# A change to a kernel

A Trainium2 kernel in raw Bass. Each change is traced through the code before it is run; then its result is given, and at the end why.

## The inputs

From the reference program:

~~~python
D_MODEL = 1024
BATCH = 1
SEQ = 512
DEPTH = 2
HEAD_DIM = 64
PLE_DIM = 256
GRID_W = 64
ROPE_THETA = 10000.0
RMS_EPS = 1e-6
D_FF = 2816
A_HEADS = 12
A_KV_HEADS = 4
A_GROUP = A_HEADS // A_KV_HEADS
A_RADIUS = 128
B_PAIRS = ((128, 1), (512, 4), (2048, 16))
B_SLOTS = 4
B_HEADS = B_SLOTS * len(B_PAIRS)
C_HEADS = D_MODEL // HEAD_DIM
NA_KH = 8
NA_KW = 16
A_Q = A_HEADS * HEAD_DIM
A_KV = A_KV_HEADS * HEAD_DIM
B_W = B_HEADS * HEAD_DIM
AB_IN = A_Q + 2 * A_KV + 3 * B_W
AB_OUT = A_Q + B_SLOTS * HEAD_DIM
C_IN = 3 * C_HEADS * HEAD_DIM
C_OUT = C_HEADS * HEAD_DIM
N_EVEN = (DEPTH + 1) // 2
N_ODD = DEPTH // 2
NEG_INF = -1e30
DEPTH_2 = 1
EPS = 1e-6
D_MIX = D_MODEL
HG_HEADS = 4
HG_DK = 128
HG_DV = 128
HG_WIDTH = HG_HEADS * HG_DV
HG_CHUNK = 64
NSA_HEADS = 8
NSA_KV_GROUPS = 2
NSA_HD = 64
NSA_WIDTH = NSA_HEADS * NSA_HD
NSA_KV = NSA_KV_GROUPS * NSA_HD
CMP_BLOCK = 32
CMP_STRIDE = 16
CMP_HIDDEN = 256
SEL_BLOCK = 64
N_SEL = 16
WINDOW = 512
Q_BLOCK = 128
TOP_K = 8
def setup_inputs(seed=0):
    out = dict(first_inputs(seed))
    for name, value in second_inputs(seed + 1).items():
        if name != "x":
            out[name + "_2"] = value
    return out
def setup_inputs(seed=0):
    import zlib
    import numpy as np
    out = dict(_drawn_inputs(seed))
    spreads = {}
    factors = {'sink_a': 56.32,
     'norm1_g_2': 2.969,
     'hg_norm_g_2': 16.467,
     'cmp_pos_k_2': 8.0,
     'cmp_b1_k_2': 60.97,
     'cmp_pos_v_2': 14.085,
     'cmp_b1_v_2': 64.0,
     'final_g_2': 7.93,
     'norm2_g_2': 4.7,
     'router_bias_2': 3.366}
    for name, (base, spread) in spreads.items():
        noise = np.random.default_rng([zlib.crc32(name.encode()), seed]).standard_normal(out[name].shape)
        drawn = base * np.exp(spread * noise) if base else spread * noise
        out[name] = __import__('jax').numpy.asarray(drawn.astype(out[name].dtype))
    for name, factor in factors.items():
        out[name] = (out[name] * factor).astype(out[name].dtype)
    return out
~~~

## The kernel

This version passes the check below. Parts that the changes do not touch are left out, as marked.

~~~python
from contextlib import ExitStack, contextmanager
import numpy as np
import concourse.bass as bass
from concourse import mybir
ALU = mybir.AluOpType
ACT = mybir.ActivationFunctionType
AX = mybir.AxisListType
F32 = mybir.dt.float32
F32R = mybir.dt.float32r
I32 = mybir.dt.int32
P = 128
T = 512
TT = T // P
D = 1024
KD = D // P
# ... lines 16 to 22 left out
N_EXP = 64
EXP_H = 256
TOP_K = 8
MAX_BLOCKS = T * TOP_K // P + N_EXP
# ... lines 27 to 68 left out
        self.eng, self.sem, self.n, self.turn = eng, sem, 0, None
# ... lines 70 to 85 left out
def block_kernel(nc, dr, out, stop_at=None):
    with ExitStack() as ctx:
        def sb(name, n):
            return ctx.enter_context(nc.sbuf_tensor(name, [P, n], F32))
        def sem(name):
            return ctx.enter_context(nc.semaphore(name))
# ... lines 92 to 102 left out
        big = sb("big", 16384)
# ... lines 104 to 106 left out
        mask = sb("mask", 3072)
# ... lines 108 to 113 left out
        std = sb("std", T)
# ... lines 115 to 117 left out
        small = sb("small", 512)
        cols = sb("cols", NCOL)
        mod = sb("mod", 64)
        ps_t = ctx.enter_context(nc.psum_tensor("ps", [P, 8 * T], F32))
# ... lines 122 to 126 left out
        sq, sil, tmp = tiles(sq_buf[:, :], T), tiles(sil_buf[:, :], T), tiles(tmp_buf[:, :], T)
        ps = tiles(ps_t[:, :], T)
# ... lines 129 to 268 left out
        mx = small[:, 0:8]
        negm = small[:, 8:16]
        den = small[:, 16:24]
        es = small[:, 24:26]
        fac = small[:, 32:40]
        rden = small[:, 40:48]
        p_in, p_upper, p_parted = sem("p_in"), sem("p_upper"), sem("p_parted")
        hg = {n: sem(f"hg_{n}") for n in ("mask_in", "sig", "ln_in", "ln", "diff", "e", "ql", "kl", "qk", "mul", "pv",
                                          "ex", "kx", "x_ps", "x_sb", "o_sq", "o_sum", "o_std", "o_out", "lbe")}
        cm = {n: sem(f"cm_{n}") for n in ("blk", "g1", "th", "hid", "kv")}
        rt = {n: sem(f"rt_{n}") for n in ("lg", "sig")}
        moe = {n: sem(f"moe_{n}") for n in ("sil", "hid", "dn", "sh")}
        tab = {n: sem(f"tab_{n}") for n in (
            "const_in",
# ... lines 283 to 288 left out
            "in",
            "blocks", "blocks_out", "row_in", "ready")}
        gathered = [sem(f"gathered{s}") for s in range(2)]
        raw_in = [[sem(f"raw_in{s}{j}") for j in range(3)] for s in range(2)]
# ... lines 293 to 309 stand in the diff
        raw_hi = [hid_buf[:, 2 * j * RAW:(2 * j + 1) * RAW] for j in range(3)]
        raw_lo = [hid_buf[:, (2 * j + 1) * RAW:(2 * j + 2) * RAW] for j in range(3)]
        xg = [sq_buf[:, :], tmp_buf[:, :]]
        xgt_hi, xgt_lo = ([tiles(b[:, s * D:(s + 1) * D], P) for s in range(2)] for b in (w_hi_buf, w_lo_buf))
        o_sb = [stage_buf[:, s * D:(s + 1) * D] for s in range(2)]
        ht_at = 16384 + NS * SCMAX
        hid_t_hi, hid_t_lo = ([tiles(hid_buf[:, ht_at + (2 * j + s) * EXP_H:ht_at + (2 * j + s + 1) * EXP_H], P)
                               for s in range(2)] for j in range(2))
        tok = big[:, 12288:16384].rearrange("p (t n) -> p t n", n=D)
# ... lines 319 to 328 stand in the diff
        slot_no, tok_no = mask[:, 704:705], mask[:, 705:709]
        BLOCKS = MAX_BLOCKS + 4
# ... lines 331 to 337 stand in the diff
        def u(phase):
            return BASE[phase][0]
        hg_e = [tmp[:, 0, :], tmp[:, 1, :], s_buf[:, 5 * T:6 * T], s_buf[:, 6 * T:7 * T]]
        hg_kl, hg_ql = ([s_buf[:, (j + s) * T:(j + s + 1) * T] for s in range(2)] for j in (0, 2))
        hg_masked = [tiles(b[:, 4 * T:5 * T], P) for b in (s_buf, pt_buf)]
        X_PAIRS = [(a, b) for a in range(TT) for b in range(a + 1, TT)]
        STAGES = ["ffn1_0", "mix_0", "ffn2_0", "ple_0", "ffn1_1", "mix_1", "ffn2_1", "ple_1", "mix_2", "moe"]
# ... lines 345 to 369 left out
        def _(sp):
            for s in range(2):
                c = slice(s * KD // 2 * T, (s + 1) * KD // 2 * T)
                sp.dma_start(h_buf[:, c], dr["xT"][:, c]).then_inc(x_in[s], 16)
            def load(phase, turn, s):
                sp.dma_start(stage[s], dr[phase][bass.ds(2 * turn + s, 1), :, :].rearrange("a p n -> p (a n)")
# ... lines 376 to 397 left out
            def load_ada(m, first):
                if not first:
                    sp.wait_ge(ada["used"], m + 1 - ADA_S)
                sp.dma_start(ada_w[m % ADA_S], dr["ada"][m, :, :]).then_inc(ada_in[m % ADA_S], 16)
# ... lines 402 to 409 left out
            def att_mask(name, ap, n, after=None):
                if after is not None:
                    sp.wait_ge(*after)
                sp.dma_start(mask[:, 0:n], dr[ap]).then_inc(ATT[name]["mask_in"], 16)
            for st in STAGES:
# ... lines 415 to 418 left out
                elif st.startswith("ple"):
                    l = st[-1]
                    sp.wait_ge(h_ready, NORM_H[f"ple_{l}"])
                    sp.dma_start(p_buf, dr["pT"][int(l), :, :]).then_inc(p_in, 16)
# ... lines 423 to 433 left out
                elif st == "mix_1":
# ... lines 435 to 439 left out
                    for hd in range(16):
# ... lines 441 to 443 left out
                        for r in range(2):
                            sp.dma_start(mask[64 * r:64 * r + 64, b + 64 * r:b + 64 * r + 960],
                                         dr["rpb"][hd, :, :]).then_inc(c_bias_in[hd % 2], 16)
                        load_ada(ADA_UNITS[st][hd], False)
                    others("out_c")
                elif st == "mix_2":
# ... lines 450 to 452 left out
                    sp.dma_start(mask[:, 0:1024], dr["mask_h"]).then_inc(hg["mask_in"], 16)
                    stream("cmp")
                    att_mask("n", "mask_n", 641, (hg["o_out"], 4))
                    stream("out_2")
# ... lines 457 to 463 stand in the diff
                    sp.wait_ge(tab["blocks"], 1)
                    sp.dma_start(dr["block_e"].rearrange("a p -> p a"), block_e).then_inc(tab["blocks_out"], 16)
                    sp.wait_ge(tab["blocks_out"], 16)
                    sp.dma_start(block_row, dr["block_e"]).then_inc(tab["row_in"], 16)
                    sp.wait_ge(tab["row_in"], 16)
                    turns = sp.value_load(n_turns[0:1, 0:1], min_val=1, max_val=MAX_BLOCKS // 2)
                    def expert_of(b):
                        return sp.value_load(block_row[0:1, b], min_val=0, max_val=N_EXP - 1)
                    def load_raw(e, s, j):
                        src = dr["exp_dn" if j == 2 else "exp_gu"][bass.ds(e, 1), :, :].rearrange("a p n -> p (a n)")
# ... lines 474 to 480 left out
                    sp.wait_ge(moe["dn"], KD)
# ... lines 482 to 484 left out
                    for s in range(2):
                        e = expert_of(slice(s + 2, s + 3))
                        for j in range(2):
                            sp.wait_ge(raw_parted[j], s + 1)
                            load_raw(e, s, j)
                    with sp.Fori(0, turns) as i:
                        for s in range(2):
                            e = expert_of(bass.ds(i * 2 + (s + 2), 1))
                            sp.wait_ge(raw_parted[2], i * 2 + (s + 1))
                            load_raw(e, s, 2)
# ... lines 495 to 506 stand in the diff
                sp.wait_ge(out_done, 16 * TT)
            else:
                sp.wait_ge(h_ready, H_AT[stop_at])
# ... lines 510 to 512 left out
        def _(pe):
# ... lines 514 to 525 left out
            def norm_sum(name):
                if name in TILEWISE:
                    for k in range(KD):
                        pe.wait_ge(sq_ready, TILE_N[name] + k + 1)
                        nc.tensor.matmul(ps[:, SUM_BANK[name], :], ones[:, :], sq[:, k % 2, :], start=(k == 0), stop=(k == KD - 1)
# ... lines 531 to 634 left out
            def hgrn():
                q, kk = tiles(big[:, R_HQ:R_HF], T), tiles(big[:, R_HF:R_HG], T)
                v = tiles(big[:, R_VI:R_VSW], T)
                def values(i):
                    hd, lv = i // 8, i % 8
                    pe.wait_ge(hg["mul"], i + 1)
                    if lv == 0 and hd >= 2:
                        pe.wait_ge(hg["o_out"], hd - 1)
# ... lines 643 to 647 left out
                for i in range(33):
# ... lines 649 to 676 left out
                    if (lv == 2 and i > 8) or i == 32:
                        pe.wait_ge(hg["o_sq"], i // 8)
                        nc.tensor.matmul(ps[:, 6, :], ones[:, :], sq[:, 0, :], start=True, stop=True).then_inc(hg["o_sum"], 1)
# ... lines 680 to 742 left out
            def ranks():
                pe.wait_ge(tab["sel"], 1)
                pe.wait_ge(tab["const_in"], 16)
# ... lines 746 to 754 left out
            def fill_table():
                hb = tiles(s_buf[:, 1536:2560], T)
                for n in range(TT * TOP_K):
                    pe.wait_ge(tab["pairs"], n + 1)
                    nc.tensor.matmul(ps[:, 6, 0:2 * BLOCKS], at_r[n % 4], at_b[n % 4], start=(n == 0),
                                     stop=(n == TT * TOP_K - 1)).then_inc(tab["filled"], 1)
                    if n % 4 == 3:
                        shared_dn(n // 4, hb)
            def shared_dn(m, hb):
                j, t = m // TT, m % TT
                if m == 0:
                    pe.wait_ge(moe["hid"], 1)
                if t == 0:
                    pe.wait_ge(loaded[j], 16 * ((u("shared") + 4 + j) // 2 + 1))
                if m >= 4:
                    pe.wait_ge(moe["sh"], m - 3)
# ... lines 771 to 773 left out
                last.then_inc(moe["dn"], 1)
            def turn_tokens(s, n, landed):
                pe.wait_ge(gathered[s], landed)
                if n is not None:
                    pe.wait_ge(bk["xt"], n)
                for k in range(KD):
                    last = nc.tensor.transpose(ps[:, k // 4, (k % 4) * P:(k % 4) * P + P], xg[s][:, k * P:k * P + P], eye[:, :])
                last.then_inc(bk["tx"], 1)
            def gate_up(s, n):
                pe.wait_ge(bk["xt"], n + 1)
                for j in range(2):
                    pe.wait_ge(raw_parted[j], n + 1)
# ... lines 786 to 790 left out
                    last.then_inc(bk["gua" if j == 0 else "gu"], 1)
            def turn_hidden(s, n):
                pe.wait_ge(bk["hid"], n + 1)
                for j in range(2):
                    last = nc.tensor.transpose(ps[:, 3, j * P:j * P + P], hid_b[s][:, j * P:j * P + P], eye[:, :])
                last.then_inc(bk["ht"], 1)
            def routed():
                pe.wait_ge(tab["ready"], 1)
                turns_n = pe.value_load(n_turns[0:1, 0:1], min_val=1, max_val=MAX_BLOCKS // 2)
                pe.sem_inc(bk["dn"], 1)
                pe.sem_inc(bk["oev"], 2)
# ... lines 802 to 805 left out
                with pe.Fori(0, turns_n) as i:
                    for s in range(2):
                        turn_tokens(s, i * 2 + (s + 2), i * 16 + 32)
                        gate_up(1 - s, i * 2 + (s + 1))
                        pe.wait_ge(bk["hts"], i * 2 + (s + 1))
                        pe.wait_ge(raw_parted[2], i * 2 + (s + 1))
                        pe.wait_ge(bk["oev"], i * 2 + (s + 1))
# ... lines 813 to 818 left out
                        last.then_inc(bk["dn"], 1)
# ... lines 820 to 828 left out
            for st in STAGES:
# ... lines 830 to 873 left out
                elif st == "moe":
# ... lines 875 to 884 left out
                    pe.wait_ge(moe["sh"], KD)
                    routed()
        @block.scalar
        def _(act):
            link = Chain(act, act_own)
            act.dma_start(cols[:, :], dr["cols"]).then_inc(consts_in, 16)
            act.dma_start(rot[:, :], dr["rot"]).then_inc(consts_in, 16)
            act.dma_start(eye[:, :], dr["eye"]).then_inc(consts_in, 16)
# ... lines 893 to 902 left out
            def squares(name, ready, n):
                for k in range(KD):
# ... lines 905 to 910 left out
                    nc.scalar.activation(sq[:, k % 2, :], h[:, k, :], ACT.Square).then_inc(sq_ready, 1)
# ... lines 912 to 928 left out
            def ffn(st):
# ... lines 930 to 932 left out
                def work(i, j):
# ... lines 934 to 937 left out
                    else:
                        act.wait_ge(evac_done, i * 2 + (U + 4))
                        nc.scalar.activation(hid_buf[:, bass.ds(i * T, T)], tmp[:, 0, :], ACT.Copy).then_inc(hid_hi_ready, 1)
# ... lines 941 to 975 left out
            def hgrn_gates():
# ... lines 977 to 979 left out
                nc.scalar.activation(big[:, R_HG:R_NQ], big[:, R_HG:R_NQ], ACT.Silu).then_inc(hg["sig"], 1)
# ... lines 981 to 985 left out
            def hgrn():
                def head_norm(hd):
                    act.wait_ge(hg["pv"], 8 * (hd + 1))
                    nc.scalar.activation(sq[:, 0, :], ps[:, 4 + hd % 2, :], ACT.Square).then_inc(hg["o_sq"], 1)
# ... lines 990 to 1015 left out
            for st in STAGES:
# ... lines 1017 to 1051 left out
                elif st == "mix_2":
# ... lines 1053 to 1059 left out
                    nc.scalar.activation(small[:, 64:72], small[:, 64:72], ACT.Exp).then_inc(hg["lbe"], 1)
# ... lines 1061 to 1072 left out
                elif st == "moe":
                    def h_tokens(t):
                        act.wait_ge(tab["xt_ps"], t + 1)
                        b = 2 + 2 * (t % 2)
                        nc.scalar.activation(x_tok[:, t, :], ps_t[:, b * T:b * T + D], ACT.Copy).then_inc(tab["xt_sb"], 1)
# ... lines 1078 to 1088 left out
                    for t in range(TT):
                        act.wait_ge(tab["tok_ps"], t + 1)
                        nc.scalar.activation(tok[:, t, :], ps_t[:, 2 * (t % 2) * T:2 * (t % 2) * T + D], ACT.Copy
                                             ).then_inc(tab["tok_sb"], 1)
                    act.wait_ge(tab["tok_ps"], TT + 1)
                    nc.scalar.activation(g2_row, ps_t[:, 0:D], ACT.Copy).then_inc(tab["tok_sb"], 1)
# ... lines 1095 to 1102 left out
                    last.then_inc(moe["sil"], 1)
                    def shared_out(m):
                        act.wait_ge(moe["dn"], m + 1)
                        j, t = m // TT, m % TT
                        nc.scalar.activation(sh_tok[:, t, j * T:(j + 1) * T], ps[:, m % 4, :], ACT.Copy).then_inc(moe["sh"], 1)
# ... lines 1108 to 1112 left out
                    def tokens(s, n):
                        act.wait_ge(bk["tx"], n)
                        nc.scalar.activation(xgt_hi[s], tiles(ps_t[:, 0:D], P), ACT.Copy).then_inc(bk["xh"], 1)
                    def silu(s, n):
                        act.wait_ge(bk["gu"], n)
                        nc.scalar.activation(sil_b[s], ps[:, 2, 0:EXP_H], ACT.Silu).then_inc(bk["sil"], 1)
                    for m in range(KD):
                        shared_out(m)
                        if m == 3:
                            raw_part(0, 0, 16)
                        elif m == 5:
# ... lines 1124 to 1131 stand in the diff
                    silu(0, 1)
                    raw_part(1, 1, 16, (bk["gu"], 1))
                    with act.Fori(0, turns_n) as i:
                        for s in range(2):
                            n = i * 2 + s
                            act.wait_ge(bk["ht"], n + 1)
                            nc.scalar.activation(hid_t_hi[s], tiles(ps[:, 3, 0:EXP_H], P), ACT.Copy).then_inc(bk["hth"], 1)
                            tokens(s, n + 3)
                            raw_part(s, 2, i * 16 + 16, (bk["dn"], n + 1))
                            raw_part(s, 0, i * 16 + 32, (bk["gua"], n + 2))
# ... lines 1142 to 1148 stand in the diff
                        act.wait_ge(fin["sum"], t + 1)
                        nc.scalar.activation(sq_buf[:, :], sh_tok[:, t, :], ACT.Square, accum_out=ssq[:, t:t + 1]
                                             ).then_inc(fin["sq"], 1)
                        act.wait_ge(fin["sq"], t + 1)
                        nc.scalar.activation(sdev[:, t:t + 1], ssq[:, t:t + 1], ACT.Sqrt, bias=eps[:, 0:1], scale=1.0 / D
                                             ).then_inc(fin["std"], 1)
        @block.gpsimd
        def _(pool):
# ... lines 1157 to 1167 left out
            def ada_unit(m):
                pool.wait_ge(ada_in[m % ADA_S], 16 * (m // ADA_S + 1))
                o = ada_acc[m // 4 % len(ada_acc)]
                for j in range(2):
# ... lines 1172 to 1174 left out
                    if k > 0:
                        link(nc.gpsimd.tensor_tensor(o, o, w, ALU.add))
                pool.sem_inc(ada["used"], 1)
            def bias_mask(hd):
# ... lines 1179 to 1182 left out
                b = mask[:, a:a + 1024].rearrange("p (a n) -> p a n", n=64)
                last = nc.gpsimd.tensor_tensor(b, b, mask[:, None, 0:64].to_broadcast([P, 16, 64]), ALU.add)
# ... lines 1185 to 1196 left out
            for st in STAGES:
# ... lines 1198 to 1214 left out
                elif st != "moe":
# ... lines 1216 to 1221 left out
                else:
                    for k in range(2 * KD):
                        g = mod[:, 40 + k:41 + k] if k < KD else col("g_final")[:, k - KD:k - KD + 1]
                        last = nc.gpsimd.tensor_scalar(diag[:, k, :], eye[:, :], g, None, ALU.mult)
                    last.then_inc(tab["diag"], 1)
                    pool.wait_ge(tab["in"], 1)
# ... lines 1228 to 1239 stand in the diff
                    gather(0, slice(2, 3), 3)
                    with pool.Fori(0, turns_n) as i:
# ... lines 1242 to 1262 stand in the diff
            dve.wait_ge(consts_in, 48)
            for s in range(2):
                dve.wait_ge(x_in[s], 16)
            dve.wait_ge(set_up, 1)
            dve.sem_inc(evac_done, 2)
            def clear_squares():
                link(nc.vector.memset(acc[:, :], 0.0))
            def add_square(hm):
                link(nc.vector.tensor_tensor(sq[:, 0, :], hm, hm, ALU.mult))
                link(nc.vector.tensor_tensor(acc[:, :], acc[:, :], sq[:, 0, :], ALU.add))
            def norm(name, dst):
                gain = col(f"g_{name}")
                dve.wait_ge(std_ready, NORM_N[name] + 1)
                link(nc.vector.reciprocal(rstd[:, :], std[:, :]))
# ... lines 1277 to 1280 left out
            def operand(name, shift=None):
                for k in range(KD):
# ... lines 1283 to 1286 left out
                    else:
                        ins = nc.vector.scalar_tensor_tensor(out=x_lo[:, k, :], in0=mixed[:, k, :], scalar=shift[:, k:k + 1],
                                                             in1=hi, op0=ALU.add, op1=ALU.subtract)
                    ins.then_inc(x_ready, 1)
            def residual(phase, name, factor, per=1, bank=0):
                U, n = BASE[phase]
                clear_squares()
                with link.loop(KD // 2, 4) as i:
                    for s in range(2):
                        dve.wait_ge(units_done, i * (2 * per) + (U + per * (s + 1)))
                        m = i * 2 + s
                        hm = h_buf[:, bass.ds(m * T, T)]
                        f = factor if isinstance(factor, float) else factor[:, bass.ds(m, 1)]
                        nc.vector.scalar_tensor_tensor(out=hm, in0=ps[:, bank + s, :], scalar=f, in1=hm,
                                                       op0=ALU.mult, op1=ALU.add).then_inc(h_ready, 1)
                        dve.wait_ge(h_ready, i * 2 + (H_AT[name] - KD + s + 1))
                        dve.sem_inc(evac_done, per)
                        add_square(hm)
                dve.sem_inc(acc_ready, 1)
            def modulation(g0, g1):
                dve.wait_ge(ada["ps"], g1)
                c = slice(4 * g0, 4 * g1)
                nc.vector.tensor_tensor(mod[:, c], ps[:, 5, c], col("b_ada")[:, c], ALU.add).then_inc(ada["read"], 1)
            def ffn(st):
# ... lines 1311 to 1314 left out
                with link.loop(NF, 0) as i:
# ... lines 1316 to 1319 left out
                    nc.vector.tensor_tensor(hid_buf[:, bass.ds(i * T + NF * T, T)], tmp[:, 0, :],
                                            hid_buf[:, bass.ds(i * T, T)].bitcast(F32), ALU.subtract).then_inc(hid_ready, 1)
# ... lines 1322 to 1331 left out
            def rope_units(phase, first, n, dst, scale):
                U = u(phase) + first
                with link.loop(n // 2, 6) as i:
                    for s in range(2):
                        dve.wait_ge(units_done, i * 2 + (U + s + 1))
                        link(rope_tile(ps[:, s, :], big[:, bass.ds(i * (2 * T) + (dst + s * T), T)], scale))
                        dve.sem_inc(evac_done, 1)
# ... lines 1339 to 1344 left out
            def token_units(phase, first, n, dst, pitch, width=256):
                U = u(phase)
                d = tiles(big[:, dst:dst + TT * pitch], pitch)
                for m in range(n):
# ... lines 1349 to 1352 left out
                    dve.sem_inc(evac_done, 2)
# ... lines 1354 to 1427 left out
            def compress():
                U = u("cmp")
                for kv in range(2):
# ... lines 1431 to 1437 left out
                    dve.sem_inc(evac_done, 4)
# ... lines 1439 to 1480 left out
            def hgrn():
# ... lines 1482 to 1514 left out
                def head_out(hd):
# ... lines 1516 to 1520 left out
                    nc.vector.tensor_tensor(mixed[:, hd, :], mixed[:, hd, :], tiles(big[:, R_HG:R_NQ], T)[:, hd, :],
                                            ALU.mult).then_inc(hg["o_out"], 1)
# ... lines 1523 to 1547 left out
            def router():
# ... lines 1549 to 1593 left out
                nc.vector.tensor_scalar(s_buf[:, 2560:2816], s_buf[:, 768:1024], IMM, None, ALU.is_equal).then_inc(tab["sel"], 1)
            def tables():
                wr, sel = tiles(s_buf[:, 1024:1280], N_EXP), tiles(s_buf[:, 2560:2816], N_EXP)
                pos, nth = s_buf[:, 2816:3072], tiles(s_buf[:, 3072:3328], N_EXP)
                terms = tiles(pt_buf[:, 0:3 * TOP_K * N_EXP], N_EXP)
                dve.wait_ge(tab["const_in"], 16)
# ... lines 1600 to 1602 left out
                nb, end, begin = small[:, 332:396], small[:, 396:460], small[:, 128:192]
                link(nc.vector.tensor_scalar(nb, count, 0.0, None, ALU.is_gt))
                for j in range(1, T // P):
                    link(nc.vector.scalar_tensor_tensor(out=nb, in0=count, scalar=float(j * P), in1=nb,
                                                        op0=ALU.is_gt, op1=ALU.add))
                link(nc.vector.tensor_tensor_scan(end, ones[:, 0:N_EXP], nb, 0.0, ALU.mult, ALU.add))
                link(nc.vector.tensor_tensor(begin, end, nb, ALU.subtract))
                be, nt = small[:, 460:461], small[:, 461:462]
# ... lines 1611 to 1614 left out
                link(nc.vector.tensor_scalar(be, be, float(N_EXP - 1), None, ALU.min))
# ... lines 1616 to 1618 left out
                link(nc.vector.tensor_scalar(blk, rank, float(P), None, ALU.is_ge))
                for j in range(2, T // P):
                    link(nc.vector.scalar_tensor_tensor(out=blk, in0=rank, scalar=float(j * P), in1=blk,
                                                        op0=ALU.is_ge, op1=ALU.add))
                link(nc.vector.scalar_tensor_tensor(out=pos, in0=blk, scalar=-float(P), in1=rank, op0=ALU.mult, op1=ALU.add))
                p3, b3 = tiles(pos, N_EXP), tiles(blk, N_EXP)
                link(nc.vector.tensor_tensor(b3, b3, begin[:, None, :].to_broadcast([P, TT, N_EXP]), ALU.add))
                for t in range(TT):
                    ins = nc.vector.tensor_tensor_scan(nth[:, t, :], ones[:, 0:N_EXP], sel[:, t, :], 0.0, ALU.mult, ALU.add)
                link(ins)
                link(nc.vector.tensor_tensor(nth, nth, sel, ALU.mult))
                for t in range(TT):
                    for k in range(TOP_K):
                        n = t * TOP_K + k
                        for c, (src, dst) in enumerate(((p3, slot_r), (b3, slot_b), (wr, slot_w))):
                            ins = nc.vector.scalar_tensor_tensor(
# ... lines 1635 to 1642 stand in the diff
                    ins = nc.vector.tensor_tensor(hb[:, j, :], sil[:, j, :], ps[:, 2 + j, :], ALU.mult)
                ins.then_inc(moe["hid"], 1)
                for n in range(TT * TOP_K):
                    if n >= 4:
                        dve.wait_ge(tab["filled"], n - 3)
                    r, b, w, t = slot_r[:, n:n + 1], slot_b[:, n:n + 1], slot_w[:, n:n + 1], n // TOP_K
                    nc.vector.tensor_scalar(at_r[n % 4], iota_t[:, 0:P], r, None, ALU.is_equal)
                    nc.vector.tensor_scalar(at_b[n % 4][:, 0:BLOCKS], iota_t[:, 0:BLOCKS], b, tok_no[:, t:t + 1],
                                            ALU.is_equal, ALU.mult)
# ... lines 1652 to 1658 stand in the diff
                    nc.vector.tensor_tensor(raw_lo[j], raw[s][j], raw_hi[j].bitcast(F32), ALU.subtract
                                            ).then_inc(raw_parted[j], 1)
                def hidden(s, b, n):
                    dve.wait_ge(bk["sil"], n)
                    nc.vector.scalar_tensor_tensor(out=hid_b[s], in0=sil_b[s], scalar=tab_w[:, b],
                                                   in1=ps[:, 2, EXP_H:2 * EXP_H], op0=ALU.mult, op1=ALU.mult).then_inc(bk["hid"], 1)
                def tokens(s, n):
                    dve.wait_ge(bk["xh"], n)
                    nc.vector.tensor_tensor(xgt_lo[s], tiles(ps_t[:, 0:D], P), xgt_hi[s].bitcast(F32), ALU.subtract
                                            ).then_inc(bk["xt"], 1)
                dve.wait_ge(tab["in"], 1)
                dve.sem_inc(tab["ready"], 1)
                turns_n = dve.value_load(n_turns[0:1, 0:1], min_val=1, max_val=MAX_BLOCKS // 2)
# ... lines 1672 to 1678 left out
                with dve.Fori(0, turns_n) as i:
                    for s in range(2):
                        n = i * 2 + s
                        dve.wait_ge(bk["hth"], n + 1)
                        nc.vector.tensor_tensor(hid_t_lo[s], tiles(ps[:, 3, 0:EXP_H], P), hid_t_hi[s].bitcast(F32),
                                                ALU.subtract).then_inc(bk["hts"], 1)
                        tokens(s, n + 3)
                        raw_part(s, 2, n + 1)
                        hidden(1 - s, bass.ds(i * 2 + (s + 1), 1), n + 2)
                        raw_part(s, 0, n + 3)
                        raw_part(s, 1, n + 3)
# ... lines 1690 to 1701 stand in the diff
                    link(nc.vector.reciprocal(sinv[:, t:t + 1], sdev[:, t:t + 1]))
                    for n in range(2):
                        c = slice(n * T, (n + 1) * T)
                        ins = nc.vector.scalar_tensor_tensor(out=x_tok[:, t, c], in0=y[:, c], scalar=sinv[:, t:t + 1],
                                                             in1=fin_row[n], op0=ALU.mult, op1=ALU.mult)
                    ins.then_inc(fin["y"], 1)
            for st in STAGES:
                if st.startswith("ffn"):
                    ffn(st)
                elif st.startswith("ple"):
# ... lines 1712 to 1716 left out
                    g = tiles(big[:, 0:8 * T], T)
                    U = u(f"pp_{l}")
                    dve.wait_ge(evac_done, U + 2)
                    for s in range(2):
                        dve.wait_ge(units_done, U + s + 1)
                        for m in range(4):
                            k = 4 * s + m
                            link(nc.vector.tensor_tensor(g[:, k, :], g[:, k, :], ps[:, k, :], ALU.mult))
                            nc.vector.tensor_tensor(h[:, k, :], h[:, k, :], g[:, k, :], ALU.add).then_inc(h_ready, 1)
                        dve.wait_ge(h_ready, H_AT[st] - KD + 4 * s + 4)
                        dve.sem_inc(evac_done, 1)
                elif st == "mix_0":
# ... lines 1729 to 1732 left out
                    token_units("v_ab", 0, 4, 20 * T, D)
                    dve.sem_inc(ATT["a"]["qkv"], 1)
                    dve.sem_inc(ATT["b"]["qkv"], 1)
                    dve.sem_inc(ATT["b"]["mask_in"], 16)
# ... lines 1737 to 1741 left out
                elif st == "mix_1":
# ... lines 1743 to 1747 left out
                    dve.sem_inc(ATT["c"]["qkv"], 1)
# ... lines 1749 to 1752 left out
                elif st == "mix_2":
# ... lines 1754 to 1760 left out
                    dve.sem_inc(h_ready, KD)
# ... lines 1762 to 1766 left out
                    for k in range(4):
# ... lines 1768 to 1771 left out
                        dve.sem_inc(evac_done, 1)
# ... lines 1773 to 1784 left out
                    dve.sem_inc(ATT["n"]["qkv"], 1)
# ... lines 1786 to 1803 left out
def _heads(w, order):
    return np.concatenate([w[:, a * HD:(a + 1) * HD] for a in order], axis=1)
def _constants():
    q, kk = np.arange(P)[:, None], np.arange(896)[None, :]
    off = kk - 384 - q
    near = kk[:, :384] - P - q
    where = lambda ok: np.where(ok, np.float32(0), np.float32(NEG)).astype(np.float32)
    mask_ab = np.concatenate([
        where(np.abs(near) <= 128), where(np.abs(near) <= 64),
        where((np.abs(off) <= 256) & (off % 4 == 0)), where((np.abs(off) <= 1024) & (off % 16 == 0))], axis=1)
    qj, kj = np.arange(64)[:, None], np.arange(64)[None, :]
# ... lines 1815 to 1817 left out
    pos = np.arange(T).reshape(TT, P).T[:, :, None]
    c = np.arange(32)[None, None, :]
    cmp_ok = (c * 16 + 31 <= pos) & (c < N_CMP)
    mask_n = np.concatenate([causal, where(cmp_ok).reshape(P, TT * 32)], axis=1)
    mask_n = np.concatenate([mask_n, (np.arange(P) >= 31).astype(np.float32)[:, None]], axis=1)
    s, t = np.arange(P)[:, None], np.arange(P)[None, :]
# ... lines 1824 to 1826 left out
        levels.append((s // (2 * half) == t // (2 * half)) & (s % (2 * half) < half) & (t % (2 * half) >= half))
    levels.append(s == t)
    mask_h = np.concatenate(levels, axis=1).astype(np.float32)
# ... lines 1830 to 1836 stand in the diff
    rot = np.concatenate([np.tile(co, (4, 1)), np.concatenate([si, -si, si, -si], axis=0)], axis=1)
    return dict(mask_ab=mask_ab, mask_c=mask_c, mask_n=mask_n, mask_h=mask_h, mask_m=mask_m, rot=rot,
                eye=np.eye(P, dtype=np.float32))
def _lay_out(i):
    f = lambda n: np.asarray(i[n])
    c = _constants()
    a = {k: c[k] for k in ("mask_ab", "mask_c", "mask_n", "mask_h", "mask_m", "rot", "eye")}
# ... lines 1844 to 1846 left out
    for l in range(2):
        for k, n in enumerate(("ffn1", "ffn2")):
            g, up = f(f"{n}_w_gate")[l], f(f"{n}_w_up")[l]
            both = np.concatenate([g.reshape(D, NF, 1, P), up.reshape(D, NF, 1, P)], axis=2).reshape(D, 2 * FF)
# ... lines 1851 to 1856 left out
    qa, ka, va, qb, kb, vb = np.split(w, [768, 1024, 1280, 2048, 2816], axis=1)
    a["in_ab"] = _units(np.concatenate([_heads(qa, order_a), qb, ka, kb], axis=1))
    a["v_ab"] = _halves(np.concatenate([va, vb], axis=1))
    w = f("w_out_ab")[0]
    a["out_ab"] = _units(np.concatenate([w[x * HD:(x + 1) * HD] for x in order_a] + [w[768:]], axis=0))
# ... lines 1862 to 1865 left out
    a["rpb"] = np.ascontiguousarray(np.stack([rpb[:, :, 63 - j:127 - j] for j in range(64)], axis=1)).reshape(16, 64, 960)
    a["ada"] = _units(f("w_ada_2")[0], T).reshape(12, P, 4, UNIT).transpose(0, 2, 1, 3).reshape(48, P, UNIT)
    order_n = [x for p in N_PAIRS for x in p]
    hq, hf, hi, hgt, nq, kc, vc, ks, vs, kw, vw, ng = np.split(
        f("w_in_2")[0], np.cumsum([512] * 5 + [128] * 6).tolist(), axis=1)
    a["in_2"] = _units(np.concatenate([hq, hf, hgt, _heads(nq, order_n), kc, vc, ks, kw], axis=1))
    a["tok_2"] = _halves(np.concatenate([hi, vs, vw, np.pad(ng, ((0, 0), (0, 232)))], axis=1))
# ... lines 1873 to 1875 left out
    a["out_2"] = _units(np.concatenate([w[:512]] + [w[512 + x * HD:512 + (x + 1) * HD] for x in order_n], axis=0))
    down = f("w_sh_dn_2")[0].reshape(2, P, 2, 512).transpose(2, 1, 0, 3).reshape(2, P, 1024)
    a["shared"] = np.concatenate([_units(f("w_sh_gu_2")[0]), down], axis=0)
    gu, dn = f("w_exp_gu_2")[0], f("w_exp_dn_2")[0]
    a["exp_gu"] = gu.reshape(N_EXP, KD, P, 2 * EXP_H).transpose(0, 2, 1, 3).reshape(N_EXP, P, -1)
    a["exp_dn"] = dn.reshape(N_EXP, 2, P, D).transpose(0, 2, 1, 3).reshape(N_EXP, P, -1)
# ... lines 1882 to 1894 left out
    a["cols"] = np.concatenate(parts, axis=1)
    assert a["cols"].shape == (P, NCOL)
    return {k: np.ascontiguousarray(v, dtype=v.dtype) for k, v in a.items()}
# ... lines 1898 to 1904 stand in the diff
def kernel(**inputs):
    import concourse.bacc as bacc
    from concourse.bass_utils import run_bass_kernel_spmd
# ... lines 1908 to 1911 left out
    return np.ascontiguousarray(r.results[0]["out_0"]).reshape(1, T, D)
~~~

## The check

Each version is built for the chip and then run in the instruction-level simulator with its race detector on. The run must end, and the outputs must be finite and agree with the reference within bounds. A version can fail by a data race, a semaphore race, a deadlock, NaN or inf, wrong values, a read of memory that it has not written, or a refusal by the build. The simulator fills memory that was never written with NaN and refuses most reads of bytes that still belong to an earlier tile.

## Change 1, to the kernel above

~~~diff
--- before.py
+++ after.py
@@ -293,17 +293,16 @@
         raw_upper = [sem(f"raw_upper{j}") for j in range(3)]
         raw_parted = [sem(f"raw_parted{j}") for j in range(3)]
         bk = {n: sem(f"bk_{n}") for n in (
-            "staged", "asked",
+            "staged", "asked", "aimed", "sent",
             "tx", "xh", "xt",
             "gua", "gu",
             "sil", "hid",
             "ht", "hth", "hts",
             "dn",
             "oev")}
-        o_out = [sem(f"o_out{s}") for s in range(2)]
-        ROWS = 12
-        row_in = [sem(f"row_in{r}") for r in range(ROWS // 4)]
-        fin = {n: sem(f"fin_{n}") for n in ("stored", "row", "sum", "sq", "std", "y")}
+        scattered = sem("scattered")
+        sums_in = [sem(f"sums_in{t}") for t in range(TT)]
+        fin = {n: sem(f"fin_{n}") for n in ("stored", "sum", "sq", "std", "y")}
         RAW = 2048
         raw = [[big[:, 12288:14336], big[:, 14336:16384], s_buf[:, 0:RAW]],
                [h_buf[:, 0:RAW], h_buf[:, RAW:2 * RAW], s_buf[:, RAW:2 * RAW]]]
@@ -319,10 +318,8 @@
         x_tok, sh_tok = (b[:, :].rearrange("p (t n) -> p t n", n=D) for b in (mixed_buf, xn_buf))
         diag = tiles(pt_buf[:, 0:2 * D], P)
         g2_row, fin_row = rot[:, 0:D], [std[:, :], rstd[:, :]]
-        rows = [big[:, r * D:(r + 1) * D] for r in range(ROWS)]
         sil_b, hid_b = ([sil_buf[:, (2 * j + s) * EXP_H:(2 * j + s + 1) * EXP_H] for s in range(2)] for j in range(2))
         slot_r, slot_b, slot_w = (pt_buf[:, 1920 + 32 * j:1952 + 32 * j] for j in range(3))
-        slot_f, slot_i = small[:, 0:32], small[:, 32:64].bitcast(I32)
         ssq, sdev, sinv = small[:, 64:68], small[:, 68:72], small[:, 72:76]
         before, iota_t = mask[:, 0:P], mask[:, P:P + T]
         iota_e2 = mask[:, 640:704]
@@ -331,7 +328,9 @@
         tab_f, tab_w = mask[:, 1024:1024 + BLOCKS], mask[:, 1024 + BLOCKS:1024 + 2 * BLOCKS]
         at_r = [mask[:, 1408 + P * j:1408 + P * (j + 1)] for j in range(4)]
         at_b = [mask[:, 1920 + 2 * BLOCKS * j:1920 + 2 * BLOCKS * (j + 1)] for j in range(4)]
+        pad_no = mask[:, 709:710]
         idx = mask[:, 1400:1402].bitcast(I32)
+        aim = mask[:, 1402:1404].bitcast(I32)
         n_turns = mask[:, 1404:1405].bitcast(I32)
         block_e = mask[:, 1405:1406].bitcast(I32)
         block_row = mask[0:1, 2752:2752 + P].bitcast(I32)
@@ -457,7 +456,7 @@
                 elif st == "moe":
                     first_two("shared")
                     sp.wait_ge(h_ready, H_AT["mix_2"])
-                    sp.dma_start(mask[:, 0:709], dr["mask_m"]).then_inc(tab["const_in"], 16)
+                    sp.dma_start(mask[:, 0:710], dr["mask_m"]).then_inc(tab["const_in"], 16)
                     others("shared")
                     sp.wait_ge(tab["tok_sb"], TT)
                     sp.dma_start(dr["tok"].rearrange("(t p) n -> p t n", p=P), tok).then_inc(tab["tok_out"], 16)
@@ -495,12 +494,12 @@
                             e = expert_of(bass.ds(i * 2 + (s + 4), 1))
                             sp.wait_ge(raw_parted[0], i * 2 + (s + 3))
                             load_raw(e, s, 0)
-                            sp.wait_ge(bk["oev"], i * 2 + (s + 3))
-                            sp.dma_start(dr["slots"][bass.ds(i * 2 + s, 1), :, :].rearrange("a p n -> p (a n)"), o_sb[s].bitcast(I32)
-                                         ).then_inc(o_out[s], 16)
                             sp.wait_ge(raw_parted[1], i * 2 + (s + 3))
                             load_raw(e, s, 1)
             if stop_at is None:
+                sp.wait_ge(fin["stored"], 1)
+                for t in range(TT):
+                    sp.dma_start(sh_tok[:, t, :], dr["y"][t * P:(t + 1) * P, :]).then_inc(sums_in[t], 16)
                 for t in range(TT):
                     sp.wait_ge(fin["y"], t + 1)
                     sp.dma_start(out[t * P:(t + 1) * P, :], x_tok[:, t, :]).then_inc(out_done, 16)
@@ -1124,8 +1123,9 @@
                             raw_part(0, 1, 16)
                     act.wait_ge(tab["blocks"], 1)
                     turns_n = act.value_load(n_turns[0:1, 0:1], min_val=1, max_val=MAX_BLOCKS // 2)
-                    for s in range(2):
-                        act.sem_inc(o_out[s], 16)
+                    act.wait_ge(moe["sh"], KD)
+                    act.dma_start(dr["y"][0:T, :].rearrange("(t p) n -> p t n", p=P), sh_tok).then_inc(scattered, 16)
+                    act.dma_start(dr["y"][T:T + P, :], sh_tok[:, 0, :]).then_inc(scattered, 16)
                     tokens(0, 1)
                     tokens(1, 2)
                     raw_part(1, 0, 16, (bk["gua"], 1))
@@ -1142,7 +1142,7 @@
                             silu(1 - s, n + 2)
                             raw_part(s, 1, i * 16 + 32, (bk["gu"], n + 2))
                             act.wait_ge(bk["dn"], n + 2)
-                            act.wait_ge(o_out[s], i * 16 + 16)
+                            act.wait_ge(scattered, i * 32 + 16 * (s + 1))
                             b = 4 + 2 * s
                             nc.scalar.activation(o_sb[s], ps_t[:, b * T:b * T + D], ACT.Copy).then_inc(bk["oev"], 1)
                     for t in range(TT):
@@ -1228,12 +1228,22 @@
                     turns_n = pool.value_load(n_turns[0:1, 0:1], min_val=1, max_val=MAX_BLOCKS // 2)
                     pool.wait_ge(tab["tok_out"], 16)
                     def gather(s, b, n):
-                        nc.gpsimd.tensor_copy(idx[:, s:s + 1], tab_f[:, b]).then_inc(bk["staged"], 1)
+                        nc.gpsimd.tensor_scalar(idx[:, s:s + 1], tab_f[:, b], float(T - 1), None, ALU.min
+                                                ).then_inc(bk["staged"], 1)
                         pool.wait_ge(bk["staged"], n)
                         pool.sem_inc(bk["asked"], 1)
                         nc.gpsimd.indirect_dma_start(
                             out=xg[s], out_offset=None, in_=dr["tok"],
                             in_offset=bass.IndirectOffsetOnAxis(ap=idx[:, s:s + 1], axis=0)).then_inc(gathered[s], 16)
+                    def scatter(s, b, n):
+                        pool.wait_ge(bk["oev"], n + 2)
+                        pool.wait_ge(scattered, n * 16 + 16)
+                        nc.gpsimd.tensor_copy(aim[:, s:s + 1], tab_f[:, b]).then_inc(bk["aimed"], 1)
+                        pool.wait_ge(bk["aimed"], n)
+                        pool.sem_inc(bk["sent"], 1)
+                        nc.gpsimd.indirect_dma_start(
+                            out=dr["y"], out_offset=bass.IndirectOffsetOnAxis(ap=aim[:, s:s + 1], axis=0),
+                            in_=o_sb[s], in_offset=None, compute_op=ALU.add).then_inc(scattered, 16)
                     for s in range(2):
                         gather(s, slice(s, s + 1), s + 1)
                     pool.wait_ge(bk["tx"], 1)
@@ -1242,21 +1252,11 @@
                         for s in range(2):
                             pool.wait_ge(bk["tx"], i * 2 + (s + 2))
                             gather(1 - s, bass.ds(i * 2 + (s + 3), 1), i * 2 + (s + 4))
+                            scatter(s, bass.ds(i * 2 + s, 1), i * 2 + (s + 1))
                     pool.wait_ge(gathered[0], turns_n * 16 + 32)
                     pool.wait_ge(gathered[1], turns_n * 16 + 16)
-                    pool.wait_ge(bk["ht"], turns_n * 2 + 1)
-                    pool.wait_ge(raw_parted[0], turns_n * 2 + 2)
-                    pool.wait_ge(raw_parted[1], turns_n * 2 + 2)
-                    for s in range(2):
-                        pool.wait_ge(o_out[s], turns_n * 16 + 16)
+                    pool.wait_ge(scattered, turns_n * 32 + 32)
                     pool.sem_inc(fin["stored"], 1)
-                    pool.wait_ge(fin["stored"], 1)
-                    for n in range(TT * TOP_K):
-                        if n >= ROWS:
-                            pool.wait_ge(fin["row"], n - ROWS + 1)
-                        nc.gpsimd.indirect_dma_start(
-                            out=rows[n % ROWS].bitcast(I32), out_offset=None, in_=dr["slots"].rearrange("b p n -> (b p) n"),
-                            in_offset=bass.IndirectOffsetOnAxis(ap=slot_i[:, n:n + 1], axis=0)).then_inc(row_in[n // 4 % 3], 16)
         @block.vector
         def _(dve):
             link = Chain(dve, dve_own)
@@ -1635,8 +1635,6 @@
                                 out=terms[:, 3 * k + c, :], in0=nth[:, t, :], scalar=float(k + 1), in1=src[:, t, :],
                                 op0=ALU.is_equal, op1=ALU.mult, accum_out=dst[:, n:n + 1])
                     link(ins)
-                link(nc.vector.scalar_tensor_tensor(out=slot_f, in0=slot_b, scalar=float(P), in1=slot_r, op0=ALU.mult, op1=ALU.add))
-                nc.vector.tensor_copy(slot_i, slot_f)
                 dve.wait_ge(moe["sil"], 1)
                 hb = tiles(s_buf[:, 1536:2560], T)
                 for j in range(2):
@@ -1652,7 +1650,10 @@
                     nc.vector.tensor_scalar(at_b[n % 4][:, BLOCKS:2 * BLOCKS], iota_t[:, 0:BLOCKS], b, w,
                                             ALU.is_equal, ALU.mult).then_inc(tab["pairs"], 1)
                 dve.wait_ge(tab["filled"], TT * TOP_K)
-                nc.vector.tensor_copy(mask[:, 1024:1024 + 2 * BLOCKS], ps[:, 6, 0:2 * BLOCKS]).then_inc(tab["in"], 1)
+                nc.vector.tensor_copy(tab_w, ps[:, 6, BLOCKS:2 * BLOCKS])
+                link(nc.vector.tensor_scalar(tab_f, ps[:, 6, 0:BLOCKS], 0.0, pad_no, ALU.is_equal, ALU.mult))
+                nc.vector.scalar_tensor_tensor(out=tab_f, in0=tab_f, scalar=-1.0, in1=ps[:, 6, 0:BLOCKS], op0=ALU.add,
+                                               op1=ALU.add).then_inc(tab["in"], 1)
             def routed():
                 def raw_part(s, j, n):
                     dve.wait_ge(raw_upper[j], n)
@@ -1690,12 +1691,7 @@
             def combine():
                 for t in range(TT):
                     y = sh_tok[:, t, :]
-                    for k in range(TOP_K):
-                        n = t * TOP_K + k
-                        if n % 4 == 0:
-                            dve.wait_ge(row_in[n // 4 % 3], 64 * (n // ROWS + 1))
-                        nc.vector.tensor_tensor(y, y, rows[n % ROWS], ALU.add).then_inc(fin["row"], 1)
-                        dve.wait_ge(fin["row"], n + 1)
+                    dve.wait_ge(sums_in[t], 16)
                     link(nc.vector.tensor_tensor(y, y, g2_row, ALU.mult))
                     nc.vector.tensor_tensor(y, y, x_tok[:, t, :], ALU.add).then_inc(fin["sum"], 1)
                     dve.wait_ge(fin["std"], t + 1)
@@ -1830,7 +1826,7 @@
     number = np.arange(P, dtype=np.float32)[:, None]
     mask_m = np.concatenate([(s < t).astype(np.float32), np.tile(np.arange(T, dtype=np.float32), (P, 1)),
                              np.tile(2 * np.arange(N_EXP, dtype=np.float32), (P, 1)),
-                             number, number + P * np.arange(TT, dtype=np.float32)], axis=1)
+                             number, number + P * np.arange(TT, dtype=np.float32) + 1, number + T + 1], axis=1)
     inv = (np.float32(10000.0) ** (-np.arange(32, dtype=np.float32) / np.float32(32))).astype(np.float32)
     ang = np.arange(T, dtype=np.float32)[None, :] * inv[:, None]
     co, si = np.cos(ang).astype(np.float32), np.sin(ang).astype(np.float32)
@@ -1898,7 +1894,7 @@
 def _program(nc, arrays, stop_at=None):
     dr = {n: nc.dram_tensor(f"in_{n}", a.shape, F32, kind="ExternalInput").ap() for n, a in arrays.items()}
     dr["tok"] = nc.dram_tensor("tokens", [T, D], F32, kind="Internal").ap()
-    dr["slots"] = nc.dram_tensor("slot_rows", [MAX_BLOCKS, P, D], I32, kind="Internal").ap()
+    dr["y"] = nc.dram_tensor("expert_sums", [T + P, D], F32, kind="Internal").ap()
     dr["block_e"] = nc.dram_tensor("block_experts", [1, P], I32, kind="Internal").ap()
     out = nc.dram_tensor("out_0", [T, D], F32, kind="ExternalOutput").ap()
     block_kernel(nc, dr, out, stop_at)
~~~

### Trace

1. The hunks in order.
 - Semaphores: adds `aimed`, `sent`, `scattered`, `sums_in[t]`; drops `o_out`, `row_in`, `fin["row"]`.
 - `rows`, `slot_f` and `slot_i` go. `pad_no` is mask column 709; `aim` is columns 1402:1404.
 - SP loads 710 mask columns, stops storing slots, and reloads `sh_tok` from `dr["y"]`.
 - ACT seeds `dr["y"]` with two DMAs on `scattered`, then waits on `scattered` before each `o_sb` write.
 - Pool clamps the gather index, adds `scatter`, and loses the row gathers and several waits.
 - DVE rebuilds `tab_f`, and `combine` takes finished sums.
 - `mask_m` holds token number + 1 and a pad number. `dr["y"]` is [640, 1024] F32.

2. Mask widths. 128 + 512 + 64 + 1 + 4 + 1 = 710, matching `mask[:, 0:710]`. `tok_no` is 705:709 and `pad_no` is 709:710. `aim` lies between `idx` (1400:1402) and `n_turns` (1404). With MAX_BLOCKS = 32 + 64 = 96 and BLOCKS = 100, the table covers 1024:1224. None of these overlap.

3. Table values. A used slot holds token+1 in PSUM: the equality with 0 gives 0, then 0 - 1 + token + 1 = token. An empty slot gives pad_no = 513 + p, then 512 + p. The largest entry, 512 + 127 = 639, is the last row of `dr["y"]`. Values 1..512 need no more significant bits than 0..511 did. The two `tab_f` operations are separated by `link`, so the [P,BLOCKS] result is not read stale. The `tab_w` copy precedes the instruction that raises `tab["in"]` on the same strict FIFO engine. Both new operations have one PSUM tensor input, and VectorE may read PSUM; the output is SBUF.

4. Could indices repeat within one scatter? The Trainium skill's DMA page says duplicate destinations lose addends. One block serves one expert, so a token appears once; pads get row 512 + p, distinct per partition. Even a wholly empty block is unique. Pads carry weight 0, so they add zeros if the operands are finite. Their gather index is clamped to 511, a written row of `tok`. Both seed DMAs together write all 640 rows. That suspicion ends there.

5. Scatter order. `scatter` number n waits `pool.wait_ge(scattered, n * 16 + 16)`. n = 1 waits 32, both seeds; n = 2 waits 48, which needs scatter 1 complete; n = 2*turns waits 32*turns + 16. The final wait `turns_n * 32 + 32` equals 32 of seeds plus 16 for each of 2*turns scatters. Successive read-modify-writes of `dr["y"]` are therefore fully separated. GpSimd is also the issuing engine that accumulation requires, and source and destination are F32.

6. `aim[:, s]` is rewritten at n for the scatter two earlier; the wait has shown n-1 and earlier complete. The copy raises `aimed`, Pool waits n, then issues. `bk["oev"]` starts at 2 from PE, so block m's evacuation gives m + 3 = n + 2, the waited value.

7. Could the loop deadlock? Pool step m issues gather m+3 before scatter m. PE step m needs gather m+2, issued in Pool step m-1 before its scatter. So PE step m can finish, ACT evacuates m, and scatter m starts. For m = 0, gather 2 comes before the loop. ACT at m waits for scatter m-2 only. No cycle appears; the last step has the same form.

8. Does ACT's wait guard `o_sb[s]`? It is `act.wait_ge(scattered, i * 32 + 16 * (s + 1))`, or 16 + 16m. Scatter k brings the total to 48 + 16k; for k = m-2 this is 16 + 16m. For m = 2 the threshold is 48, scatter 0. Data protection holds from m = 2 on, since scatter k+1 is issued only after the total of scatter k.

9. Which increments meet the first values? ACT issues `act.dma_start(dr["y"][0:T, :]...).then_inc(scattered, 16)` and then `act.dma_start(dr["y"][T:T + P, :]...).then_inc(scattered, 16)` with no wait between. The next wait on this semaphore by ACT is m = 0, threshold 16. Both seeds may be in flight, with total increment 32. The threshold can be met by the first, by the second, or by a mixture of partial counts. The Trainium skill's DMA page says exactly this of two in-flight DMAs on one semaphore, and that completion is not FIFO per issuing engine. Does another wait establish 32 before it? Pool waits 32 only in scatter 1, which needs `oev` = 3, raised by the very evacuation behind ACT's wait. The waits on `tx`, `gu`, `ht`, `dn` do not depend on the seeds. Nothing orders the second increment against the wait for 16.

10. Does a data hazard follow? The m = 0 wait protects no seed data: the seeds read `sh_tok`, and `o_sb` is `stage_buf`. So values stay correct, but the ambiguity stands as a semaphore matter. Elsewhere the counts are whole groups: `consts_in` is waited at 48 after three DMAs, and the removed `row_in` was waited at 64 for four.

11. The m = 1 wait of 32 needs both seeds, and scatter 1 cannot contribute before 32 is reached. Only the value 16 is ambiguous.

12. Tail. Pool raises `fin["stored"]` after all scatters, SP loads each `sh_tok` slice with its own `sums_in[t]`, and DVE waits 16. The seed reads of `sh_tok` finished inside `scattered`. ACT's seeds follow `moe["sh"]` = KD, so `sh_tok` is written. The removed waits on `ht` and `raw_parted` guarded `rows` in `big`, which the tail no longer writes. Square's write to `sq_buf` comes after both retained `gathered` waits: xg[0] receives 2 + turns gathers (16*turns + 32), xg[1] 1 + turns.

13. Semaphores rise by 7 - 6 = 1; the full total cannot be formed.

14. Forecast: data ordering, indices and values hold. The remaining fault is ACT's wait for 16 on `scattered` with two unordered DMA increments of 16 outstanding, present on the structure of every run. A detector that examines which increments can satisfy a wait should report it at the first evacuation.

Verdict before the run: it fails with a semaphore race (chance of passing: 35 in 100).

### Result

The version failed with a semaphore race.

~~~text
SemaphoreRace: Activation (I-10633) waits for semaphore $234 scattered >= 16, which can be met by Activation (I-10579) (incremented it to 16) and also by Activation (I-10580) (incremented it to 32): on hardware the wait may pass after either.
~~~

## Trying a fix

Step 9 found this fault: I-10579 and I-10580 are the two seed DMAs into `dr["y"]`, taking `scattered` to 16 and 32, and the wait for 16 is ACT's at `i` = 0, `s` = 0. Ordering the second seed after the first cures it and keeps every later threshold.

~~~diff
--- before.py
+++ after.py
@@ -1126,4 +1126,5 @@
                     act.wait_ge(moe["sh"], KD)
                     act.dma_start(dr["y"][0:T, :].rearrange("(t p) n -> p t n", p=P), sh_tok).then_inc(scattered, 16)
+                    act.wait_ge(scattered, 16)
                     act.dma_start(dr["y"][T:T + P, :], sh_tok[:, 0, :]).then_inc(scattered, 16)
                     tokens(0, 1)
~~~

The new wait can be met by the first seed alone, since no scatter is issued before 32. The second seed then follows the increment that ACT's wait for 16 counts, so leaving it uncounted is safe. Every scatter already waits for the preceding total. No cycle arises, because the first seed depends only on `moe["sh"]`. The remaining risk is a second fault in the scatter or the tail that this message hid. Chance of passing: 80 in 100.

The patched version stopped with an error in the simulator.

~~~text
RuntimeError: Attempt to update semaphore #234 scattered in software dma but it must start at 0 and instead its value is 32
~~~

### A second try, on top of the first

The first fault is gone: the message now concerns the first software DMA on `scattered`, not a wait. The value 32 is the two ACT seeds, 16 each; the Pool's first `scatter` waits for exactly `n * 16 + 16` = 32 and then hands the same semaphore to its `indirect_dma_start`. The Trainium skill's DMA page requires a semaphore to be 0 at its first DMA use, and the simulator enforces that for the software path. Change 1 seeded from ACT, which is a hardware path, so the semaphore was already raised. A repair can make the first increment a software one. Issuing both seeds from `pool`, still separated by the wait for 16, does that and keeps the thresholds of both engines; a separate seed semaphore would leave ACT's first wait without a count.

~~~diff
--- before.py
+++ after.py
@@ -1124,8 +1124,4 @@
                     act.wait_ge(tab["blocks"], 1)
                     turns_n = act.value_load(n_turns[0:1, 0:1], min_val=1, max_val=MAX_BLOCKS // 2)
-                    act.wait_ge(moe["sh"], KD)
-                    act.dma_start(dr["y"][0:T, :].rearrange("(t p) n -> p t n", p=P), sh_tok).then_inc(scattered, 16)
-                    act.wait_ge(scattered, 16)
-                    act.dma_start(dr["y"][T:T + P, :], sh_tok[:, 0, :]).then_inc(scattered, 16)
                     tokens(0, 1)
                     tokens(1, 2)
@@ -1250,4 +1246,8 @@
                     pool.wait_ge(bk["tx"], 1)
                     gather(0, slice(2, 3), 3)
+                    pool.wait_ge(moe["sh"], KD)
+                    pool.dma_start(dr["y"][0:T, :].rearrange("(t p) n -> p t n", p=P), sh_tok).then_inc(scattered, 16)
+                    pool.wait_ge(scattered, 16)
+                    pool.dma_start(dr["y"][T:T + P, :], sh_tok[:, 0, :]).then_inc(scattered, 16)
                     with pool.Fori(0, turns_n) as i:
                         for s in range(2):
~~~

`scattered` is 0 when the Pool issues the first seed, and only Pool DMAs raise it afterwards. ACT's waits still count 16 and 32 for the seeds. Pool reaches them after `bk["tx"]` = 1, which precedes ACT's first `o_sb` write, and neither seed needs that write, so no cycle forms. The risks are that direct and indirect software DMAs may not share a semaphore, and a fault in the scatters that has not yet been reached. Chance of passing: 77 in 100.

The patched version passed the check.

The pass confirms that direct and indirect Pool DMAs may share `scattered`; the patched version was not run on a chip. It cures both faults, but the seeds now follow `bk["tx"]`, no longer overlap, and hold Pool before its loop. "Depends only on `moe["sh"]`" is false: ACT also waited for `tab["blocks"]`. A separate seed semaphore was not ruled out either: it would have needed other thresholds in the waits of ACT and Pool. That the first fault was "gone" was shown by this pass too.

## Why change 1 failed

The message and the Trainium skill's DMA page agree that two DMAs in flight on one semaphore make an intermediate count ambiguous. Before the change each `o_sb[s]` had its own `o_out[s]`, raised to 16 by one `sem_inc` and then by SP's stores.

The second message is the simulator's rule: a semaphore must be 0 when its first software DMA updates it, even if hardware DMAs raised it before. The Trainium skill's DMA page asks for 0 at the first DMA use of any kind, which the first ACT seed met. The kernel before the change raised `o_out` to 16 before SP's hardware stores and passed, so the check did not refuse that there.

On a chip the failing wait looks harmless (not run): at block 0 no scatter has read `o_sb[0]`, the seeds read `sh_tok`, and every scatter first needs at least 32. Block 1's 32 needs both seeds. The checker alone objects.

The trace in hindsight. The forecast named the first fault rightly, and step 9 decided it; steps 10 and 11 correctly limit it to the first value. Step 14's "The remaining fault" was too narrow: step 5 counted 32 from the ACT seeds before the first scatter and did not ask whether a software DMA may start from there. Step 7 is also false: "ACT at m waits for scatter m-2 only". With threshold 16 + 16m, blocks 0 and 1 wait for 16 and 32, both supplied by the seeds; step 11 effectively corrects this. Step 12's claim that the removed `ht` and `raw_parted` waits "guarded `rows` in `big`" rests on left-out lines: `rows` ends at 12288, exactly where printed `raw` begins. The data-order and index arguments are supported by the patched version, which keeps the scatter scheme.

To carry over. When a change issues several DMAs on one semaphore without waits between them, check every wait whose threshold is below their combined total, even where another engine waits for the full total. An increment that such a wait does not count is safe if it is ordered after the wait, or after the increments that the wait counts; it races if it is ordered after neither. Check also that a semaphore is still 0 when its first software DMA is issued.
